# A change to a kernel

A Trainium2 kernel in raw Bass. Each change is traced through the code before it is run; then its result is given, and at the end why.

## The inputs

From the reference program:

~~~python
D_MODEL = 2048
BATCH = 1
SEQ = 256
DEPTH = 2
D_MIX = D_MODEL
D_POOL = D_MIX // 2
POOL_WINDOWS = (2, 4, 8, 16)
N_POOL_GROUPS = len(POOL_WINDOWS)
POOL_C = D_POOL // N_POOL_GROUPS
N_HEADS = 8
NOPE_DIM = 128
ROPE_DIM = 64
V_DIM = 128
D_ATT = N_HEADS * V_DIM
Q_LORA = D_MODEL // 4
KV_LORA = D_MODEL // 4
ROPE_THETA = 10000.0
Q_BLOCK = 128
D_IN = D_POOL + Q_LORA + KV_LORA + ROPE_DIM
D_FF = 5632
CONV_W = 3
PLE_DIM = 256
EPS = 1e-6
kernel_name = 'hybrid_pool_mla_convffn_ple'
_drawn_inputs = setup_inputs
def setup_inputs(seed: int = 0) -> dict:
    key = jax.random.key(seed)
    ks = jax.random.split(key, 24)
    f32 = jnp.float32
    def nrm(k, shape, fan_in):
        return jax.random.normal(k, shape, f32) * (fan_in ** -0.5)
    def gain(k, shape):
        return 1.0 + 0.02 * jax.random.normal(k, shape, f32)
    return {
        'x': jax.random.normal(ks[0], (BATCH, SEQ, D_MODEL), f32),
        'p': jax.random.normal(ks[1], (DEPTH, BATCH, SEQ, PLE_DIM), f32),
        'positions': jnp.broadcast_to(jnp.arange(SEQ, dtype=jnp.int32), (BATCH, SEQ)),
        'norm_mix_g': gain(ks[2], (DEPTH, D_MODEL)),
        'w_in': nrm(ks[3], (DEPTH, D_MODEL, D_IN), D_MODEL),
        'pool_w': nrm(ks[4], (DEPTH, N_POOL_GROUPS, POOL_C, POOL_C), POOL_C),
        'pool_scale': gain(ks[5], (DEPTH, D_POOL)),
        'q_norm_g': gain(ks[6], (DEPTH, Q_LORA)),
        'w_uq': nrm(ks[7], (DEPTH, Q_LORA, N_HEADS * (NOPE_DIM + ROPE_DIM)), Q_LORA),
        'kv_norm_g': gain(ks[8], (DEPTH, KV_LORA)),
        'w_ukv': nrm(ks[9], (DEPTH, KV_LORA, N_HEADS * (NOPE_DIM + V_DIM)), KV_LORA),
        'w_out': nrm(ks[10], (DEPTH, D_MIX, D_MODEL), D_MIX),
        'norm_ffn_g': gain(ks[11], (DEPTH, D_MODEL)),
        'w_up': nrm(ks[12], (DEPTH, D_MODEL, 2 * D_FF), D_MODEL),
        'conv_w': nrm(ks[13], (DEPTH, CONV_W, D_FF), CONV_W),
        'conv_b': 0.01 * jax.random.normal(ks[14], (DEPTH, D_FF), f32),
        'w_down': nrm(ks[15], (DEPTH, D_FF, D_MODEL), D_FF),
        'norm_ple_g': gain(ks[16], (DEPTH, D_MODEL)),
        'w_ple': nrm(ks[17], (DEPTH, PLE_DIM, D_MODEL), PLE_DIM),
        'w_ple_gate': nrm(ks[18], (DEPTH, D_MODEL, D_MODEL), D_MODEL),
        'final_norm_g': gain(ks[19], (D_MODEL,)),
    }
def setup_inputs(seed=0):
    import zlib
    import numpy as np
    out = dict(_drawn_inputs(seed))
    spreads = {}
    factors = {'norm_mix_g': 3.844,
     'pool_scale': 3.944,
     'q_norm_g': 8.0,
     'kv_norm_g': 8.0,
     'norm_ffn_g': 3.499,
     'conv_b': 8.0,
     'norm_ple_g': 8.0,
     'final_norm_g': 2.917}
    for name, (base, spread) in spreads.items():
        noise = np.random.default_rng([zlib.crc32(name.encode()), seed]).standard_normal(out[name].shape)
        drawn = base * np.exp(spread * noise) if base else spread * noise
        out[name] = __import__('jax').numpy.asarray(drawn.astype(out[name].dtype))
    for name, factor in factors.items():
        out[name] = (out[name] * factor).astype(out[name].dtype)
    return out
~~~

## The kernel

This version passes the check below. Parts that the changes do not touch are left out, as marked.

~~~python
from contextlib import ExitStack
import numpy as np
import concourse.bass as bass
from concourse import mybir
P = 128
F32 = mybir.dt.float32
F32R = mybir.dt.float32r
I32 = mybir.dt.int32
ACT = mybir.ActivationFunctionType
ALU = mybir.AluOpType
POOL_WINDOWS = (2, 4, 8, 16)
HEADS, NOPE, ROPE, VDIM = 8, 128, 64, 128
# ... lines 13 to 22 left out
BLK = 512
# ... lines 24 to 33 left out
def layer_plan(d_model, d_ff):
# ... lines 35 to 39 left out
    for name, n in (("cq", per_block), ("ckr", 6), ("pool", 2 * per_block), ("uq", 3),
                    ("ukv", 4), ("poolw", 1), ("out", n_blk * per_block), ("ffn", units * 3 * per_block),
# ... lines 42 to 45 left out
    for name, n in (("cq", 1), ("ckv", 1), ("kr", 1), ("pool", 2), ("qrope", 1), ("qnope", 2), ("knope", 2),
                    ("v", 2), ("poolw", 2), ("out", n_blk), ("ffn", 2 + ACC_UNIT * (units - 1) + n_blk),
# ... lines 48 to 51 left out
    for name, n in (("mix", kt // 2), ("cq", 2), ("kr", 1), ("ckv", 2), ("diff", 4), ("qrope", 2),
                    ("heads", 3 * HEADS), ("ffn_norm", kt // 2), ("rows", ROWS_JOBS), ("ffn", 4 + JOB_UNIT * (units - 1)),
# ... lines 54 to 71 left out
    for name, ends in (("out", (11, 15, 23, 31)), ("ffn", (7, 7)),
                       ("ple", (1, 1, 9, 17, 19, 19, 27, 35))):
        for i, m in enumerate(ends):
# ... lines 75 to 91 left out
def build(nc, x, p, positions, norm_mix_g, w_in, pool_w, pool_scale, q_norm_g, w_uq, kv_norm_g, w_ukv,
# ... lines 93 to 111 left out
    M_UNIT = 2 * CH["ffn"] + 4 * (KT // 4)
    M_DOWN = M_UNIT + (UNITS - 1) * UNIT_HALVES
    SCALE = float(NOPE + ROPE) ** -0.5
# ... lines 115 to 120 left out
    assert BLOCKS % 2 == 0 and JOBS % T_BANKS == 0 and JB["ffn"] % T_BANKS == 0 and BL["ffn"] % 2 == 0
    JS, JT, JY = head_jobs(JB["heads"])
    LAST = plan["last"]
    FFN_JOBS = JB["p"] - JB["ffn"]
    POOL_JOBS = 4
    TURNS = JOBS - POOL_JOBS - (ROWS_JOBS - 1) - FFN_JOBS - (P_JOBS - 1)
    def turned(l, job):
        n = job
        for name, skipped in (("diff", POOL_JOBS), ("rows", ROWS_JOBS - 1), ("ffn", FFN_JOBS), ("p", P_JOBS - 1)):
# ... lines 130 to 133 left out
    POOL_S = 3 * KT
    FKT = D_FF // P
    TAP = [POOL_S + PKT + t * FKT for t in range(3)]
# ... lines 137 to 141 left out
    with ExitStack() as ctx:
        def sb(name, shape, dt=F32, scope=ctx):
            return scope.enter_context(nc.sbuf_tensor(name, shape, dt))
        def sem(name):
            return ctx.enter_context(nc.semaphore(name))
# ... lines 147 to 149 left out
        rstd = {n: rstds[:, i, :] for i, n in enumerate(("mix", "q", "kv", "ffn", "ple", "final"))}
# ... lines 151 to 248 left out
        t_done = sem("t_done")
        x_landed = [sem(f"x_landed{i}") for i in range(N_BLK)]
        mix_landed = sem("mix_landed")
        rows_landed = sem("rows_landed")
        conv_landed = sem("conv_landed")
        lat_landed = sem("lat_landed")
        pos_landed = sem("pos_landed")
        p_landed = sem("p_landed")
        fin_landed = sem("fin_landed")
        stored = sem("stored")
        pool_setup = sem("pool_setup")
        dve_setup = sem("dve_setup")
        act_setup = sem("act_setup")
        prm_t = sem("prm_t")
        prm_ready = sem("prm_ready")
        h_ready = sem("h_ready")
        sq_done = sem("sq_done")
        sq_lat_done = sem("sq_lat_done")
        rstd_step = sem("rstd_step")
        rstd_done = sem("rstd_done")
        lat_norm = sem("lat_norm")
        hT_hi = sem("hT_hi")
        lat_hi = sem("lat_hi")
        kr_out = sem("kr_out")
        kr_step = sem("kr_step")
        kr_hi = sem("kr_hi")
        u_lo = sem("u_lo")
        win_step = sem("win_step")
        diff_done = sem("diff_done")
        diff_hi = sem("diff_hi")
        diff_lo = sem("diff_lo")
        qr_step = sem("qr_step")
        qr_hi = sem("qr_hi")
        qk_hi = sem("qk_hi")
        v_hi = sem("v_hi")
        ypool_hi = sem("ypool_hi")
        s_ready = sem("s_ready")
        e_done = sem("e_done")
        p_rec = sem("p_rec")
        p_norm = sem("p_norm")
        s_sum = sem("s_sum")
        pt_hi = sem("pt_hi")
        y_hi = sem("y_hi")
        rows_wide = sem("rows_wide")
        rows_done = sem("rows_done")
        gate_step = sem("gate_step")
        up_done = sem("up_done")
        gate_lo = sem("gate_lo")
        up_lo = sem("up_lo")
        conv_step = sem("conv_step")
        tap_done = sem("tap_done")
        h_taken = sem("h_taken")
        first_scaled = sem("first_scaled")
        first_added = sem("first_added")
        silu_done = sem("silu_done")
        conv_done = sem("conv_done")
        g_done = sem("g_done")
        g_hi = sem("g_hi")
        g_lo = sem("g_lo")
        p_hi = sem("p_hi")
        ple_step = sem("ple_step")
        fin_done = sem("fin_done")
        fin_gained = sem("fin_gained")
        fin_wide = sem("fin_wide")
        fin_step = sem("fin_step")
        fin_last = sem("fin_last")
        first_rows = sem("first_rows")
        h_part = sem("h_part")
        corners_zero = sem("corners_zero")
        corner_folded = sem("corner_folded")
        h_kept = sem("h_kept")
        s_step = sem("s_step")
        s_split_hi = sem("s_split_hi")
        s_split_lo = sem("s_split_lo")
        t_made = sem("t_made")
        staged = sem("staged")
        added = sem("added")
        stage_free = sem("stage_free")
        stage_seen = sem("stage_seen")
        sums = ((corner_b[:, 0], corner_b[:, 1], corner_b[:, 2], corner_b[:, 3]),
                (corner_3[:, 0], corner_3[:, 1], corner_3[:, 2], corner_4[:, :]))
        LAT_Q, LAT_KV = 0, LKT
        DIFF = 2 * LKT
        Q_T, K_T = 0, HEADS
        HJ = KT // 2
        SQ = N_BLK - 1
        STEPS = 4 + 2 + 2 + 4 + 5
        WIN_STEPS = 1 + 2 * (2 + 1) + sum(w.bit_length() for w in POOL_WINDOWS)
        def half_of(m):
            return m % HALF_SLOTS
        def span(m):
            i = m // 2 - CH["ckr"]
            n = LATE[i % len(LATE)] // 2 * LW if 0 <= i < 2 * len(LATE) else HALF
            return (m % 2) * n, n
        def block_ready(eng, l, b):
            eng.wait_ge(w_used, l * HALVES + (HALF_SLOTS + LAST[b] + 1))
        def halves_used(eng, l, m, w=None):
            base = l * HALVES if w is None else l * HALVES + w * UNIT_HALVES
            eng.wait_ge(w_used, base + (HALF_SLOTS + m + 1))
        def chunk_of(m):
            return m // 2 if m < M_DOWN else (m - EXTRA) // 2
        B11, B21, B22, T1, T3, T4, T2 = range(CORNERS)
        FORM_AT = 8
        BANKS_FIRST = ((3, 0), (1,), (2,))
        T_ORDER = (T1, T3, T2, T4)
        TAKEN = (B11, T1, T3, T2, T4)[0:TAKES]
        KEPT = (B21, B22, T4)[0:KEEPS]
# ... lines 356 to 513 left out
        def _(pool):
# ... lines 515 to 522 left out
            for i, value in enumerate((1.0 / D, 1.0 / LORA, EPS, -0.5, 0.5)):
# ... lines 524 to 544 left out
                pool.dma_start(prm_all[:, 0:L, c0:c0 + LKT], g.rearrange("l (p k) -> p l k", k=LKT)).then_inc(
                    lat_landed, 16)
            def factor(done, src, dst, n_terms, step0, halved=False):
                k = 0
                pool.wait_ge(rstd_done, done + 1)
                if src.shape[-1] == N_BLK and len(src.shape) == 3:
                    pool.tensor_tensor(part[:, :, :], src[:, :, 0:2], src[:, :, 2:4], ALU.add).then_inc(rstd_step, 1)
                    pool.wait_ge(rstd_step, step0 + 1)
                    pool.tensor_tensor(mean[:, :], part[:, :, 0], part[:, :, 1], ALU.add).then_inc(rstd_step, 1)
                    pool.wait_ge(rstd_step, step0 + 2)
                    k, src = 2, mean[:, :]
                pool.tensor_tensor(mean[:, :], src, consts[:, n_terms, :], ALU.mult).then_inc(rstd_step, 1)
                pool.wait_ge(rstd_step, step0 + k + 1)
                pool.tensor_tensor(mean[:, :], mean[:, :], consts[:, C_EPS, :], ALU.add).then_inc(rstd_step, 1)
                pool.wait_ge(rstd_step, step0 + k + 2)
                ins = pool.tensor_tensor(dst[:, :], mean[:, :], consts[:, C_POWER, :], ALU.pow)
                if halved:
                    ins.then_inc(rstd_step, 1)
                    pool.wait_ge(rstd_step, step0 + k + 3)
                    ins = pool.tensor_tensor(dst[:, :], dst[:, :], consts[:, C_HALF, :], ALU.mult)
                ins.then_inc(rstd_done, 1)
            p_v = p.rearrange("l o (t p) n -> l p (o t) n", p=P)
            pool.sem_inc(rstd_done, 1)
            pool.sem_inc(stage_free, 2)
            for l in range(L):
                pool.wait_ge(sq_done, TT * (3 * N_BLK * l + SQ + 2))
                factor(5 * l + 0, sumsq[:, :, :], rstd["mix"], C_D, STEPS * l)
                pool.wait_ge(sq_lat_done, 2 * TT * l + TT)
                factor(5 * l + 1, sumsq_lat[:, 0, :], rstd["q"], C_LORA, STEPS * l + 4)
                pool.wait_ge(sq_lat_done, 2 * TT * l + 2 * TT)
                factor(5 * l + 2, sumsq_lat[:, 1, :], rstd["kv"], C_LORA, STEPS * l + 6)
                pool.wait_ge(sq_done, TT * (3 * N_BLK * l + SQ + N_BLK + 2))
                factor(5 * l + 3, sumsq[:, :, :], rstd["ffn"], C_D, STEPS * l + 8)
                block_ready(pool, l, BL["ffn"])
                pool.dma_start(p_tok[:, :, :], p_v[bass.ds(l, 1)].rearrange("l p t n -> p (l t) n")).then_inc(
                    p_landed, 16)
                pool.memset(corner_b[:, :, :], 0.0).then_inc(corners_zero, 1)
                pool.memset(corner_3[:, :, :], 0.0).then_inc(corners_zero, 1)
                pool.memset(corner_4[:, :], 0.0).then_inc(corners_zero, 1)
                pool.wait_ge(corners_zero, 3 * l + 3)
                def products_added(v, second):
                    p1, p7, p6, p5 = sums[second]
                    for i, dst in enumerate((p1, p5, p7, p6)):
                        pool.wait_ge(staged, taken(l, v, second, i + 1))
                        pool.sem_inc(stage_seen, 1)
                        pool.dma_start(dst, stage[:, second, i, :], accum_op=ALU.add).then_inc(added, 16)
                    pool.wait_ge(added, 16 * TAKES * phases(l, v, second))
                    pool.sem_inc(stage_free, 1)
                with pool.Fori(1, UNITS - 1) as u:
                    products_added(u - 1, 0)
# ... lines 595 to 601 stand in the diff
                products_added(UNITS - 2, 1)
                pool.wait_ge(sq_done, TT * (3 * N_BLK * l + SQ + 2 * N_BLK + 2))
                factor(5 * l + 4, sumsq[:, :, :], rstd["ple"], C_D, STEPS * l + 12, halved=True)
            pool.wait_ge(h_ready, 3 * N_BLK * L)
            pool.dma_start(fin_g[:, :], final_norm_g.rearrange("(o n) -> o n", o=1).broadcast_to([P, D])).then_inc(
                fin_landed, 16)
            pool.wait_ge(fin_landed, 16)
            for j in range(N_BLK - 1):
                pool.wait_ge(h_ready, 3 * N_BLK * L + 1 + j)
                cols = slice(j * BLK, (j + 1) * BLK)
                pool.tensor_tensor(h_g[:, :, cols], h[:, :, cols],
                                   fin_g[:, cols].unsqueeze(1).broadcast_to([P, TT, BLK]), ALU.mult).then_inc(
                                       fin_gained, 1)
            pool.wait_ge(rstd_done, 5 * L + 1)
            pool.wait_ge(sq_done, TT * (3 * N_BLK * L + SQ + 1))
            k = STEPS * L
            for dst, a, b, op in ((part[:, :, 0], sumsq[:, :, 0], sumsq[:, :, 1], ALU.add),
                                  (part[:, :, 1], part[:, :, 0], sumsq[:, :, 2], ALU.add),
                                  (part[:, :, 0], part[:, :, 1], consts[:, C_D, :], ALU.mult),
                                  (part[:, :, 1], part[:, :, 0], consts[:, C_EPS, :], ALU.add)):
                pool.tensor_tensor(dst, a, b, op).then_inc(rstd_step, 1)
                k += 1
                pool.wait_ge(rstd_step, k)
            for t in range(TT):
                pool.wait_ge(fin_step, t + 1)
                pool.tensor_tensor(rstd["final"][:, t:t + 1], mean[:, t:t + 1], consts[:, C_POWER, t:t + 1],
                                   ALU.pow).then_inc(rstd_done, 1)
        @block.scalar
        def _(act):
            copy = nc.scalar.activation
            act.sem_inc(staged, TAKES)
            act.dma_start(rows_g[0:KT], norm_mix_g.rearrange("l (k p) -> k l p", p=P)).then_inc(mix_landed, 16)
            act.dma_start(h[:, :, 0:S], x_v[:, :, 0:S]).then_inc(x_landed[0], 16)
            act.dma_start(h[:, :, S:BLK], x_v[:, :, S:BLK]).then_inc(x_rest, 16)
            def split(l, m):
                c = chunk_of(m)
                if m % HALVES == 0:
                    act.wait_ge(first_landed, l * 16 + (m // HALVES * 16 + 16))
                elif l == 0 and m == 2:
                    act.wait_ge(second_landed, 16)
                else:
                    act.wait_ge(raw_landed[c % RAW_SLOTS],
                                l * (CHUNKS // RAW_SLOTS * 16) + (c // RAW_SLOTS * 16 + 16))
                act.wait_ge(w_used, l * HALVES + m + 1)
                at, n = span(m)
                copy(w_hi[:, half_of(m), 0:n], raw[:, c % RAW_SLOTS, at:at + n], ACT.Copy).then_inc(hi_done, 1)
            def steps(l, a, b):
                for m in range(a, b):
                    if l * HALVES + m + AHEAD < L * HALVES:
                        split(l, m + AHEAD)
            act.sem_inc(sq_done, TT)
            def gained(l, job, dst, kt, gain, done):
                act.wait_ge(t_ready, turned(l, job))
                for i in range(2):
                    ins = copy(dst[0][:, kt + i, :], tps[:, job % T_BANKS, i * S:(i + 1) * S], ACT.Copy,
                               scale=scalar_of(gain + i))
# ... lines 658 to 662 left out
            copy(w_hi[:, 0, 0:BLK], raw[:, 0, 0:BLK], ACT.Copy).then_inc(quarter_hi, 1)
# ... lines 664 to 666 left out
            copy(w_hi[:, 0, BLK:HALF], raw[:, 0, BLK:HALF], ACT.Copy).then_inc(hi_done, 1)
# ... lines 668 to 688 left out
            def last_tanh(l, t):
# ... lines 690 to 695 left out
                copy(sg[:, 1, t, :], acc[b % 2][:, t, :], ACT.Tanh, scale=rstd["ple"][:, t:t + 1]).then_inc(
                    acc_free[b % 2], 1)
            def whole(l, b, bank, dst, done):
                copy(dst, acc[b % 2][:, bank, :], ACT.Copy).then_inc(done, 1)
            for l in range(L):
# ... lines 701 to 725 left out
                def latent(i):
                    b = BL["cq"] + 2 * i
                    block_ready(act, l, b)
                    if i == 0:
                        act.wait_ge(rstd_done, 5 * l + 2)
                        for t in range(TT):
                            copy(lat[:, i, t, :], acc[b % 2][:, t, :], ACT.Copy,
                                 scale=rstd["mix"][:, t:t + 1]).then_inc(acc_free[b % 2], 1)
                    else:
                        for t in range(TT):
                            copy(kr_in[:, t, :], acc[b % 2][:, t, KVR:LW], ACT.Copy,
                                 scale=rstd["mix"][:, t:t + 1]).then_inc(kr_out, 1)
                        for t in range(TT):
                            copy(lat[:, i, t, LW:LORA], acc[b % 2][:, t, 0:KVR], ACT.Copy,
                                 scale=rstd["mix"][:, t:t + 1]).then_inc(acc_free[b % 2], 1)
# ... lines 741 to 755 left out
                for t in range(TT):
                    copy(lat[:, 1, t, 0:LW], acc[b % 2][:, t, 0:LW], ACT.Copy,
                         scale=rstd["mix"][:, t:t + 1]).then_inc(acc_free[b % 2], 1)
# ... lines 759 to 765 left out
                copy(k_hi[:, :], bank, ACT.Copy).then_inc(kr_hi, 1)
# ... lines 767 to 769 left out
                def pooled(i):
                    u = u_pool[i][:, :, PAD:PAD + S]
                    if i == 0:
                        for k in range(2):
                            b = BL["pool"] + k
                            block_ready(act, l, b)
                            copy(u[:, 2 * k:2 * k + 2, :], acc[b % 2][:, :, S:2 * S], ACT.Copy).then_inc(u_lo, 1)
                    else:
                        halves_used(act, l, 2 * CH["pool"] + 15)
                        copy(u[:, 0:3, :], tps[:, 1:4, S:2 * S], ACT.Copy).then_inc(u_lo, 1)
                        copy(u[:, 3, :], tps[:, 0, S:2 * S], ACT.Copy).then_inc(u_lo, 1)
                def diffs(i, k):
                    act.wait_ge(diff_done, 4 * l + 2 * i + k + 1)
                    kt = DIFF + 4 * i + 2 * k
                    copy(xb[0][:, kt:kt + 2, :], u_pool[i][:, 2 * k:2 * k + 2, PAD:PAD + S], ACT.Copy).then_inc(
# ... lines 785 to 792 left out
                def qk(b, kt, number=None):
# ... lines 794 to 797 left out
                    for k in range(2):
                        copy(xa[0][:, kt + 2 * k:kt + 2 * k + 2, :], acc[b % 2][:, k, :].rearrange(
                            "p (a b) -> p a b", b=S), ACT.Copy).then_inc(qk_hi, 1)
# ... lines 801 to 807 left out
                for i in range(2):
# ... lines 809 to 811 left out
                    copy(q_both[0:ROPE, 2 * i:2 * i + 2, 0, :], pair[0:ROPE], ACT.Copy)
                    copy(q_both[ROPE:P, 2 * i:2 * i + 2, 1, :], pair[ROPE:P], ACT.Copy).then_inc(qr_hi, 1)
# ... lines 814 to 827 left out
                def pool_rows(n):
                    b = BL["poolw"] + n
                    block_ready(act, l, b)
                    for k in range(4):
                        kt = 4 * n + k
                        copy(xb[0][:, kt, :], acc[b % 2][:, k // 2, (k % 2) * S:(k % 2 + 1) * S], ACT.Copy,
                             scale=scalar_of(POOL_S + kt)).then_inc(ypool_hi, 1)
                for i in range(HEADS + 2):
# ... lines 836 to 839 left out
                    if i >= 2:
                        act.wait_ge(t_ready, turned(l, JY[i - 2]))
                        copy(xb[0][:, PKT + i - 2, :], tps[:, JY[i - 2] % T_BANKS, 0:S], ACT.Copy).then_inc(y_hi, 1)
                    if 1 <= i <= HEADS:
                        act.wait_ge(t_ready, turned(l, JT[i - 1]))
                        copy(pt[0][:, :], tps[:, JT[i - 1] % T_BANKS, 0:3 * P], ACT.Copy).then_inc(pt_hi, 1)
                    if i < HEADS:
                        act.wait_ge(s_ready, HEADS * l + i + 1)
                        copy(prob[:, i % 2, 0:P], prob[:, i % 2, 0:P], ACT.Exp, bias=nmx[:, i % 2, 0:1],
                             scale=SCALE, accum_out=psums[:, i % 2, 0:1])
                        copy(prob[:, i % 2, P:3 * P], prob[:, i % 2, P:3 * P], ACT.Exp, bias=nmx[:, i % 2, 1:2],
                             scale=SCALE, accum_out=psums[:, i % 2, 1:2]).then_inc(e_done, 1)
                    if i == 1:
                        pool_rows(1)
                        steps(l, 50, 51)
                    elif 1 < i <= HEADS:
                        steps(l, 49 + i, 50 + i)
                def norm_job(job0, i, dst, gain):
                    gained(l, job0 + i, dst, 2 * i, gain + 2 * i, hT_hi)
                def out_job(j):
                    for i in (2 * j, 2 * j + 1):
                        norm_job(JB["ffn_norm"], i, xa, G_FFN)
                steps(l, 59, 66)
                squares(l, 0, 1)
                out_job(0)
                steps(l, 66, 70)
                squares(l, 1, 2)
                out_job(1)
                steps(l, 70, 78)
                squares(l, 2, 3)
                out_job(2)
                steps(l, 78, 86)
                squares(l, 3, 4)
                out_job(3)
                def split_u(v, n):
                    at, half = raw_half(n)
                    c = CH["ffn"] + 2 * (KT // 4) + at
                    m = M_UNIT + n
                    act.wait_ge(raw_landed[c % RAW_SLOTS], l * (CHUNKS // RAW_SLOTS * 16)
                                + v * (UNIT_CHUNKS // RAW_SLOTS * 16) + (c // RAW_SLOTS * 16 + 16))
                    if form_of(n) in T_ORDER:
                        act.wait_ge(t_made, made(l, v, n // PHASE, T_ORDER.index(form_of(n)) + 1))
                    act.wait_ge(w_used, l * HALVES + v * UNIT_HALVES + (m + 1))
                    copy(w_hi[:, half_of(m), :], raw[:, c % RAW_SLOTS, half * HALF:(half + 1) * HALF],
                         ACT.Copy).then_inc(hi_done, 1)
                def gate_low(used):
                    for k in range(2):
                        used()
                        copy(gate_f[:, 2 * k:2 * k + 2, :], acc[k][:, :, S:2 * S], ACT.Copy).then_inc(gate_lo, 1)
                def silu(u):
                    act.wait_ge(conv_done, UNITS * l + u + 1)
                    copy(gate_f[:, :, :], conv[:, :, :], ACT.Silu).then_inc(silu_done, 1)
                def up_low(u, used):
# ... lines 893 to 898 stand in the diff
                        copy(conv[:, ft, :], gate_f[:, ft, :], ACT.Identity,
                             bias=prm[:, bass.ds(4 * u + (BIAS + ft), 1)],
                             scale=prm[:, bass.ds(4 * u + (TAP[2] + ft), 1)]).then_inc(tap_done, 1)
                def first_unit():
                    m0 = 2 * CH["ffn"]
                    steps(l, m0 + 2, m0 + 9)
                    gate_low(lambda: block_ready(act, l, BL["ffn"]))
                    steps(l, m0 + 9, m0 + 11)
                    tap_2(0)
                    steps(l, m0 + 11, m0 + 13)
                    silu(0)
                    steps(l, m0 + 13, m0 + 17)
                def unit(u, v, ends):
                    def go(a, b):
                        for n in range(a, b):
                            split_u(v, n + AHEAD)
                    def take(second, k, bank, scale=1.0):
                        halves_used(act, l, M_UNIT + PHASE * second + FORM_AT + k, v)
                        if k == B11:
                            act.wait_ge(stage_free, phases(l, v, second))
                        copy(stage[:, second, TAKEN.index(k), :], bank, ACT.Copy, scale=scale).then_inc(staged, 1)
                    up_low(u - 1, lambda: halves_used(act, l, M_UNIT - 1, v))
                    go(1, 3)
                    act.wait_ge(g_done, UNITS * l + u)
                    copy(gt[0][:, :, :], conv[:, :, :], ACT.Copy).then_inc(g_hi, 1)
                    go(3, 5)
                    act.wait_ge(s_step, 4 * (UNITS - 1) * l + 4 * v + 4)
                    copy(s_hi[:, :, :, :].rearrange("p c k s -> p (c k s)"), up_f[:, :, :].rearrange("p a s -> p (a s)"),
                         ACT.Copy).then_inc(s_split_hi, 1)
                    go(5, 10)
                    take(0, B11, tps[:, 0, :])
                    go(10, 13)
                    take(0, T1, tps[:, 3, :])
                    go(13, 14)
                    take(0, T3, tps[:, 0, :])
                    go(14, 16)
                    take(0, T2, tps[:, 2, :])
                    gate_low(lambda: halves_used(act, l, M_UNIT + 7, v))
                    go(16, 18)
                    tap_2(u)
                    if not ends:
                        go(18, 23)
                        silu(u)
                        go(23, 25)
                        take(1, B11, acc[0][:, 0, :])
                        go(25, 28)
                        take(1, T1, acc[1][:, 1, :])
                        go(28, 29)
                        take(1, T3, acc[0][:, 0, :])
# ... lines 948 to 969 stand in the diff
                    take(1, T2, tps[:, 2, :])
                first_unit()
                with act.Fori(1, UNITS - 1) as u:
                    unit(u, u - 1, False)
                unit(UNITS - 1, UNITS - 2, True)
                d0 = M_DOWN
                def ple_job(j):
                    for i in (2 * j, 2 * j + 1):
                        norm_job(JB["ple_norm"], i, xb, G_PLE)
                steps(l, d0, d0 + 1)
                act.wait_ge(t_ready, turned(l, JB["p"]))
                copy(ppt[0][:, :, :].rearrange("p a b -> p (a b)"), tps[:, JB["p"] % T_BANKS, :], ACT.Copy).then_inc(
                    p_hi, 1)
                steps(l, d0 + 1, d0 + 3)
                e0 = d0 + 2 * N_BLK
                def pw_out(i):
                    for k in range(2):
                        b = BL["ple"] + 4 * i + k
                        if k == 0:
                            act.wait_ge(pair_ready, 5 * l + 4 + i)
                        else:
                            block_ready(act, l, b)
                        for t in range(TT):
                            copy(pw[:, i, t, k * BLK:(k + 1) * BLK], acc[b % 2][:, t, :], ACT.Copy).then_inc(
                                acc_free[b % 2], 1)
                def gate_tanh(j):
                    b = BL["ple"] + 2 + j + 2 * (j // 2)
                    if j < N_BLK - 1:
                        block_ready(act, l, b)
                    if j == 0:
                        act.wait_ge(rstd_done, 5 * l + 6)
                    if j >= 2:
                        act.wait_ge(h_ready, 3 * N_BLK * l + N_BLK + 2 * N_BLK + j - 1)
                    for t in range(TT):
                        if j == N_BLK - 1:
                            last_tanh(l, t)
                        else:
                            copy(sg[:, j % 2, t, :], acc[b % 2][:, t, :], ACT.Tanh,
                                 scale=rstd["ple"][:, t:t + 1]).then_inc(acc_free[b % 2], 1)
                for j in range(N_BLK - 1):
                    squares(l, j, N_BLK + j + 1)
                    if j % 2 == 0:
                        act.wait_ge(stage_free, phases(l, UNITS - 2, j // 2) + 2)
                    ple_job(j)
                    steps(l, d0 + 3 + 2 * j, d0 + 5 + 2 * j)
                squares(l, 3, 2 * N_BLK)
                steps(l, d0 + 9, e0 + 2)
                pw_out(0)
                ple_job(3)
                steps(l, e0 + 2, e0 + 12)
# ... lines 1020 to 1042 left out
            def scale_rows(t):
                act.wait_ge(rstd_done, 5 * L + 2 + t)
                act.wait_ge(fin_gained, 2)
                copy(h_g[:, t, 0:2 * BLK], h_g[:, t, 0:2 * BLK], ACT.Copy, scale=rstd["final"][:, t:t + 1]).then_inc(
# ... lines 1047 to 1059 left out
        def _(dve):
# ... lines 1061 to 1111 left out
            def angles():
# ... lines 1113 to 1119 left out
                for i in range(2):
                    step(dve.tensor_scalar(turns[:, i], ang[:, :, :], float(1.0 / (2.0 * np.pi)), 0.25 * i, ALU.mult,
                                           ALU.add))
                after()
                magic = 1.5 * 2.0 ** 23
                step(dve.tensor_scalar(turns[:, :], turns[:, :], magic, None, ALU.add))
# ... lines 1126 to 1131 left out
                for i in range(2):
                    step(dve.scalar_tensor_tensor(red[:, i], turns[:, i], -parts[0], ang[:, :, :], ALU.mult, ALU.add))
                after()
                for c in parts[1:]:
                    step(dve.scalar_tensor_tensor(red[:, :], turns[:, :], -c, red[:, :], ALU.mult, ALU.add))
                    after()
                step(dve.tensor_scalar(red[:, 1], red[:, 1], float(np.pi / 2), None, ALU.add))
# ... lines 1139 to 1149 left out
            for l in range(L):
# ... lines 1151 to 1166 left out
                def latent(i):
                    dve.wait_ge(rstd_done, 5 * l + 3 + i)
                    for t in range(TT):
                        ins = dve.tensor_scalar(lat[:, i, t, :], lat[:, i, t, :],
                                                rstd[("q", "kv")[i]][:, t:t + 1], None, ALU.mult)
# ... lines 1172 to 1192 left out
                dve.tensor_tensor(o2, o2, kr_tmp[:, 1], ALU.add).then_inc(kr_step, 1)
                dve.wait_ge(kr_step, 3 * l + 2)
                dve.wait_ge(rstd_done, 5 * l + 2)
                for t in range(TT):
                    dve.tensor_scalar(u_pool[1][:, t, PAD:PAD + P], ident[:, :], 0.0, rstd["mix"][:, t:t + 1], ALU.mult,
                                      ALU.add)
# ... lines 1199 to 1216 left out
                def pooled(i):
# ... lines 1218 to 1221 left out
                    for k in range(2):
# ... lines 1223 to 1229 left out
                        win_next(dve.tensor_tensor(u[:, tiles, :], bank, u[:, tiles, :], ALU.add))
# ... lines 1231 to 1239 left out
                def windows(i, k):
# ... lines 1241 to 1245 left out
                    while shift < w:
                        to = win[:, flip]
                        win_ready()
                        win_next(dve.tensor_tensor(to[:, :, PAD:PAD + S], src[:, :, PAD:PAD + S],
                                                   src[:, :, PAD - shift:PAD + S - shift], ALU.add))
# ... lines 1251 to 1278 left out
                for t in range(TT):
# ... lines 1280 to 1292 left out
                    dve.tensor_tensor(o2, o2, tmp[1], ALU.add).then_inc(qr_step, 1)
# ... lines 1294 to 1343 left out
                for i in range(HEADS + 2):
                    k = i % 2
                    if i < HEADS:
# ... lines 1347 to 1349 left out
                        dve.tensor_tensor(prob[:, k, 0:P], bank[:, P:2 * P], mask[:, P:2 * P], ALU.add).then_inc(
                            s_sum, 1)
                        dve.tensor_tensor_reduce(prob[:, k, P:3 * P], bank[:, 2 * P:4 * P], mask[:, :], 1.0, MASKED,
                                                 ALU.add, ALU.max, mx[:, k, 1:2])
                        dve.wait_ge(s_sum, HEADS * l + i + 1)
                        dve.tensor_tensor_reduce(prob[:, k, 0:P], bank[:, 0:P], prob[:, k, 0:P], 1.0, MASKED,
                                                 ALU.add, ALU.max, mx[:, k, 0:1]).then_inc(t_done, 1)
# ... lines 1357 to 1384 left out
                def add_block(l, b, j, kept=None):
                    block_ready(dve, l, b)
                    for t in range(TT):
                        hb = h[:, t, j * BLK:(j + 1) * BLK]
                        if b < BL["ffn"]:
                            ins = dve.tensor_tensor(hb, acc[b % 2][:, t, :], hb, ALU.add)
# ... lines 1391 to 1397 left out
                    dve.wait_ge(corner_folded, 8 * l + 4 * (j // 2) + 2 * (j % 2) + 2)
# ... lines 1399 to 1402 left out
                def by_token(dst, src, t):
                    return dve.scalar_tensor_tensor(dst, src, rstd["ffn"][:, t:t + 1], dst, ALU.mult, ALU.add)
# ... lines 1405 to 1423 left out
                def split_u(v, n):
                    at, half = raw_half(n)
                    slot = (CH["ffn"] + 2 * (KT // 4) + at) % RAW_SLOTS
# ... lines 1427 to 1431 left out
                def t_sum(v, second, k):
                    c = CH["ffn"] + 2 * (KT // 4) + PHASE_CHUNKS * second
# ... lines 1434 to 1443 left out
                def s_sums(v, k):
# ... lines 1445 to 1447 left out
                    dst, a, b, op = ((s_f[:, 1], a21, a22, ALU.add), (s_f[:, 2], a11, a21, ALU.subtract),
# ... lines 1449 to 1457 left out
                def gate_sum(u, k):
                    dve.wait_ge(gate_lo, 2 * UNITS * l + 2 * u + (k + 1))
                    dve.tensor_tensor(gate_f[:, 2 * k:2 * k + 2, :], acc[k][:, :, 0:S], gate_f[:, 2 * k:2 * k + 2, :],
                                      ALU.add).then_inc(gate_step, 1)
# ... lines 1462 to 1466 left out
                def tap_1(u):
                    for ft in range(4):
                        dve.wait_ge(tap_done, 4 * UNITS * l + 4 * u + (ft + 1))
                        dve.scalar_tensor_tensor(conv[:, ft, 1:S], gate_f[:, ft, 0:S - 1], tap(u, 1, ft), conv[:, ft, 1:S],
                                                 ALU.mult, ALU.add).then_inc(conv_step, 1)
                def tap_0(u):
                    for ft in range(4):
                        dve.wait_ge(conv_step, 4 * UNITS * l + 4 * u + (ft + 1))
                        ins = dve.scalar_tensor_tensor(conv[:, ft, 2:S], gate_f[:, ft, 0:S - 2], tap(u, 0, ft),
                                                       conv[:, ft, 2:S], ALU.mult, ALU.add)
                    ins.then_inc(conv_done, 1)
                def up_sum(u):
                    dve.wait_ge(up_lo, UNITS * l + u + 1)
                    dve.tensor_tensor(up_f[:, :, :], tps[:, :, 0:S], up_f[:, :, :], ALU.add).then_inc(up_done, 1)
# ... lines 1481 to 1485 left out
                def first_unit():
                    m0 = 2 * CH["ffn"]
                    def rows_spread():
                        dve.wait_ge(rstd_done, 5 * l + 5)
                        for t in range(TT):
                            ins = dve.tensor_scalar(up_f[:, t, 0:P], ident[:, :], 0.0, rstd["ffn"][:, t:t + 1],
                                                    ALU.mult, ALU.add)
                        ins.then_inc(rows_wide, 1)
                    def rows_kept():
                        dve.wait_ge(t_ready, turned(l, JB["rows"]))
                        dve.tensor_copy(rstd_row[:, :], tps[:, JB["rows"] % T_BANKS, 0:S]).then_inc(t_done, ROWS_JOBS)
                        dve.wait_ge(t_done, JOBS * l + (JB["ffn"] + T_BANKS))
# ... lines 1498 to 1514 left out
                def corners_summed(second, k):
                    p1, p7, p6, p5 = sums[second]
                    dst, src = ((p6, p1), (p7, p6), (p6, p5), (p5, p7))[k]
                    if k == 0:
                        dve.wait_ge(stage_free, phases(l, UNITS - 2, second) + 2)
                    else:
                        dve.wait_ge(corner_folded, 8 * l + 4 * second + k)
                    dve.tensor_tensor(dst, dst, src, ALU.add).then_inc(corner_folded, 1)
                def unit(u, v, ends):
                    def go(a, b):
                        for n in range(a, b):
                            split_u(v, n + AHEAD)
# ... lines 1527 to 1565 left out
                    go(18, 19)
                    tap_0(u)
                    go(19, 20)
                    t_sum(v, 1, 1)
                    if ends:
                        corners_summed(0, 0)
                        corners_summed(0, 1)
                    t_sum(v, 1, 2)
                    go(20, 22)
                    t_sum(v, 1, 3)
                    t_sum(v, 1, 4)
                    if ends:
                        corners_summed(0, 2)
                        corners_summed(0, 3)
                    if not ends:
                        go(22, 26)
                        from_bank(1, B21, acc[0][:, 1, :])
                        go(26, 27)
                        from_bank(1, B22, acc[1][:, 0, :])
                        go(27, 29)
                        from_bank(1, T4, acc[0][:, 1, :])
                        go(29, 30)
                        return
                    go(22, 23)
                    up_sum(u)
                    go(23, 24)
                    gated(u)
                    go(24, 26)
                    dve.wait_ge(g_hi, UNITS * l + UNITS)
                    lo(xa[1][:, 0:4, :], conv[:, :, :], xa[0][:, 0:4, :]).then_inc(g_lo, 1)
                    go(26, 27)
                    from_bank(1, B21, acc[1][:, 0, :])
                    from_bank(1, B22, acc[1][:, 1, :])
                    go(27, 28)
                    from_bank(1, T4, tps[:, 1, :])
                    go(28, 30)
                first_unit()
                with dve.Fori(1, UNITS - 1) as u:
                    unit(u, u - 1, False)
                unit(UNITS - 1, UNITS - 2, True)
                d0 = M_DOWN
                e0 = d0 + 2 * N_BLK
                bd = BL["ple"] - N_BLK
                def ple_job(j):
                    for i in (2 * j, 2 * j + 1):
                        gained(l, JB["ple_norm"] + i, xb, 2 * i, G_PLE + 2 * i, hT_hi, 3 * HJ * l + 2 * HJ + i + 1)
                steps(l, d0, d0 + 1)
                dve.wait_ge(p_hi, l + 1)
                two = lambda x: x[:, :, :].rearrange("p a b -> p (a b)")
                lo(two(ppt[1]), tps[:, JB["p"] % T_BANKS, :], two(ppt[0])).then_inc(t_done, P_JOBS)
# ... lines 1616 to 1623 stand in the diff
                        corners_summed(1, 0)
                        corners_summed(1, 1)
                        add_block(l, bd + 2, 2, (p1, p7))
                        corners_summed(1, 2)
                        corners_summed(1, 3)
                        add_block(l, bd + 3, 3, (p6, p5))
                    steps(l, d0 + 2 + 2 * j, d0 + 3 + 2 * j)
                    ple_job(j)
                    steps(l, d0 + 3 + 2 * j, d0 + 4 + 2 * j)
                def last_gain(t, cols):
                    dve.wait_ge(fin_landed, 16)
                    dve.tensor_tensor(h_g[:, t, cols], h[:, t, cols], fin_g[:, cols], ALU.mult).then_inc(fin_last, 1)
                def mean_of(t):
                    dve.wait_ge(sq_done, TT * (3 * N_BLK * L + SQ + 1) + t + 1)
                    dve.wait_ge(rstd_step, STEPS * L + 4)
                    dve.scalar_tensor_tensor(mean[:, t:t + 1], sumsq[:, t, SQ:SQ + 1], 1.0 / D, part[:, t:t + 1, 1],
                                             ALU.mult, ALU.add).then_inc(fin_step, 1)
                def scaled(t, cols):
                    dve.wait_ge(rstd_done, 5 * L + 2 + t)
                    dve.wait_ge(fin_gained, N_BLK - 1)
                    dve.wait_ge(fin_last, t + 1)
                    dve.tensor_scalar(h_g[:, t, cols], h_g[:, t, cols], rstd["final"][:, t:t + 1], None,
                                      ALU.mult).then_inc(fin_done, 1)
                def gate(j):
                    b = BL["ple"] + 2 + j + 2 * (j // 2)
                    if j < N_BLK - 1:
                        dve.wait_ge(acc_free[b % 2], BLOCKS * l + 2 * (b // 2 + 2))
                    if j % 2 == 0:
                        bp = BL["ple"] + 4 * (j // 2) + 1
                        dve.wait_ge(acc_free[bp % 2], BLOCKS * l + 2 * (bp // 2 + 2))
                    pj = slice((j % 2) * BLK, (j % 2 + 1) * BLK)
                    def opened(t):
                        sgt = sg[:, j % 2, t, :]
                        dve.scalar_tensor_tensor(sgt, sgt, 1.0, pw[:, j // 2, t, pj], ALU.add,
                                                 ALU.mult).then_inc(ple_step, 1)
                    def added(t):
                        hb = h[:, t, j * BLK:(j + 1) * BLK]
                        dve.wait_ge(ple_step, TT * N_BLK * l + TT * j + t + 1)
                        return dve.scalar_tensor_tensor(hb, sg[:, j % 2, t, :], 0.5, hb, ALU.mult, ALU.add)
                    if j < N_BLK - 1:
                        for t in range(TT):
                            opened(t)
                        for t in range(TT):
                            ins = added(t)
                    elif l < L - 1:
                        for t in range(TT):
                            dve.wait_ge(acc_free[b % 2], BLOCKS * l + (2 * (b // 2 + 1) + t + 1))
                            opened(t)
                            ins = added(t)
                            if t < TT - 1:
# ... lines 1674 to 1707 left out
        def _(pe):
# ... lines 1709 to 1808 left out
            for l in range(L):
# ... lines 1810 to 2111 left out
                def first_unit():
                    m0 = 2 * CH["ffn"]
                    bank_of = gate_bank(BL["ffn"], None)
# ... lines 2115 to 2126 left out
                    by_rows(m0 + 8, up_bank(JB["ffn"], None), 0, 8)
# ... lines 2128 to 2157 left out
                def unit(u, v, ends):
                    b0, j0 = BL["ffn"] + 2, JB["ffn"] + 4
# ... lines 2160 to 2314 left out
~~~

## The check

Each version is built for the chip and then run in the instruction-level simulator with its race detector on. The run must end, and the outputs must be finite and agree with the reference within bounds. A version can fail by a data race, a semaphore race, a deadlock, NaN or inf, wrong values, a read of memory that it has not written, or a refusal by the build. The simulator fills memory that was never written with NaN and refuses most reads of bytes that still belong to an earlier tile. The race detector takes semaphore waits and drains, with what follows from them, as order. Queue order serves between TensorE's matmuls and transposes, except in the row-tile case below; on another engine it does not order a compute instruction's write after an earlier compute instruction's read, whatever the distance. It also counts as data races, when nothing orders them, two engines on one PSUM bank and 32-partition quadrant, reads included; two matmuls from different row tiles of one tiling mode into one bank and quadrant; and two Pool instructions in which different Q7 cores both read or both write the same 16 partitions, the cores being counted from each operand's start partition. A wait on an engine's compute instruction covers its earlier compute instructions. Most reads of SBUF or PSUM bytes last written under another tensor's name are refused, padding included.

## Change 1, to the kernel above

~~~diff
--- before.py
+++ after.py
@@ -595,7 +595,7 @@
                     products_added(u - 1, 1)
                 products_added(UNITS - 2, 0)
                 p1, p7, p6, p5 = sums[0]
-                for k, (held, t, j) in enumerate(((p1, 0, 0), (p6, 0, 1), (p7, 1, 0), (p5, 1, 1))):
+                for k, (held, t, j) in enumerate(((p1, 0, 0), (p7, 1, 0), (p6, 0, 1), (p5, 1, 1))):
                     pool.wait_ge(first_scaled, 4 * l + k + 1)
                     pool.sem_inc(stage_seen, 1)
                     pool.dma_start(h[:, t, j * BLK:(j + 1) * BLK], held, accum_op=ALU.add).then_inc(first_added, 16)
@@ -893,6 +893,11 @@
                     used()
                     act.wait_ge(conv_done, UNITS * l + u + 1)
                     copy(up_f[:, :, :], tps[:, :, S:2 * S], ACT.Copy).then_inc(up_lo, 1)
+                def first_scaled_by_token(j):
+                    p1, p7, p6, p5 = sums[0]
+                    act.wait_ge(corner_folded, 8 * l + 4)
+                    for t, held in enumerate(((p1, p7), (p6, p5))[j]):
+                        copy(held, held, ACT.Copy, scale=rstd["ffn"][:, t:t + 1]).then_inc(first_scaled, 1)
                 def tap_2(u):
                     act.wait_ge(gate_step, 3 * UNITS * l + 3 * u + 3)
                     for ft in range(4):
@@ -948,22 +953,19 @@
                         go(29, 31)
                         take(1, T2, acc[1][:, 0, :])
                         return
-                    go(18, 20)
-                    p1, p7, p6, p5 = sums[0]
-                    for k, (held, t) in enumerate(((p1, 0), (p6, 0), (p7, 1), (p5, 1))):
-                        go(20 + k, 21 + k)
-                        if k == 0:
-                            silu(u)
-                        act.wait_ge(corner_folded, 8 * l + (1, 3, 4, 4)[k])
-                        copy(held, held, ACT.Copy, scale=rstd["ffn"][:, t:t + 1]).then_inc(first_scaled, 1)
+                    go(18, 23)
+                    silu(u)
+                    go(23, 24)
                     up_low(u, lambda: halves_used(act, l, M_UNIT + PHASE + 7, v))
                     go(24, 25)
                     take(1, B11, acc[0][:, 0, :])
+                    first_scaled_by_token(0)
                     go(25, 26)
                     act.wait_ge(g_done, UNITS * l + UNITS)
                     copy(xa[0][:, 0:4, :], conv[:, :, :], ACT.Copy).then_inc(g_hi, 1)
                     go(26, 28)
                     take(1, T1, acc[0][:, 1, :])
+                    first_scaled_by_token(1)
                     go(28, 29)
                     take(1, T3, tps[:, 0, :])
                     go(29, 30)
@@ -1616,8 +1618,7 @@
                 steps(l, d0 + 1, d0 + 2)
                 for j in range(N_BLK):
                     if j < 2:
-                        if j == 0:
-                            dve.wait_ge(first_added, 64 * l + 64)
+                        dve.wait_ge(first_added, 64 * l + 32 * j + 32)
                         add_block(l, bd + j, j)
                     elif j == 2:
                         p1, p7, p6, p5 = sums[1]
~~~

### Trace

1. The hunks in order.
 - Pool, line 598: the order of the four accumulating DMAs into `h` changes from p1, p6, p7, p5 to p1, p7, p6, p5. It touches `first_scaled`, `stage_seen`, `first_added`, `h` and the corner buffers.
 - ACT: a new helper `first_scaled_by_token(j)` scales two corner sums in place. It waits on `corner_folded` and increments `first_scaled`.
 - ACT, tail of `unit` with `ends`: the old loop of four scalings goes. `silu(u)` moves from after `go(20, 21)` to after `go(18, 23)`. The helper is called after `take(1, B11, ...)` and after `take(1, T1, ...)`.
 - DVE, down-projection loop: one wait for `64 * l + 64` at j = 0 becomes a wait for `64 * l + 32 * j + 32` at j = 0 and j = 1.

2. Pairing of data and number. `sums[0]` unpacks as p1, p7, p6, p5. The helper with j = 0 scales p1 by column t = 0 and p7 by t = 1; with j = 1 it scales p6 by t = 0 and p5 by t = 1. Pool issues (p1, t 0, block 0), (p7, t 1, block 0), (p6, t 0, block 1), (p5, t 1, block 1). The old code also gave p1 and p6 token tile 0, and p7 and p5 tile 1. Values and destinations agree, and `first_scaled` value 4l+k+1 matches the k-th ACT copy in the new order.

3. Are the sums final when scaled? `corners_summed(0, k)` runs p6 += p1, p7 += p6, p6 += p5, p5 += p7, with `corner_folded` rising by 1 each time. The new wait is `8 * l + 4`, which is after all four folds, so none of them can still read p1 or write p7. It is at least as strong as each of the removed waits 1, 3, 4, 4. The copies are in place on SBUF with a per-partition scale, and their bytes were set by `pool.memset` and the accumulating DMAs under the same names. That closes reads and operand legality.

4. Does ACT now block someone it depends on? The folds on DVE stand after `go(19, 20)` and after `t_sum(v, 1, 4)`. Fold 0 waits for `stage_free`, which Pool raises at the end of `products_added(UNITS - 2, 0)`, before Pool's wait on `first_scaled`. The second phase needs `products_added(UNITS - 2, 1)`, which Pool reaches only after `first_scaled` 4l+4, hence after ACT's `take(1, T1, ...)`. The printed waits of the takes up to T1 are on `halves_used` and, for B11, on `stage_free` at `phases(l, v, 1)`. The body of `phases` is left out. Its printed uses, with the initial `sem_inc(stage_free, 2)` and the `+ 2` in the fold wait, fit a count that needs the release of the preceding trip. On that reading the printed lines show no cycle. No printed line waits on `stage_seen`; readers in left-out lines, if there are any, cannot be followed.

5. Moved `silu`. The old calls covered go indices 18 to 24; the new ones cover 18 to 23 and then 23 to 24, the same set in order. `silu(u)` waits for `conv_done`, raised in DVE's `tap_0(u)` after its `go(18, 19)`. `up_low` follows and carries its own wait on `conv_done`. The body of `gated`, which uses the silu result, is left out, but DVE calls it after `go(22, 23)` and `up_sum(u)`, and `up_sum` already needs `up_lo`, which ACT raises after the silu in both versions. The order of silu, then up_low, is kept.

6. Now the split wait. Pool's loop is:
 `pool.wait_ge(first_scaled, 4 * l + k + 1)`, `pool.sem_inc(stage_seen, 1)`, `pool.dma_start(...).then_inc(first_added, 16)`.
 For l = 0 the four DMAs bring `first_added` to a total of 64. No Pool line between the DMAs waits on `first_added`. DMA k = 2 waits only for ACT's third scaling, not for DMA 0 or 1 to land.

7. Who waits? DVE at j = 0 now waits for 32 and then calls `add_block(l, bd, 0)`, which reads and writes `h[:, t, 0:512]` for both token tiles. It means to wait for DMAs 0 and 1. Could DMAs 2 and 3 contribute to that 32? Suppose DMA 0 has posted all 16, DMA 1 has posted 12 and DMA 2 has posted 4: the sum is 32, while shares of p7 into `h[:, 1, 0:512]` are still in flight. The Trainium skill's DMA page says that a DMA's engines finish independently, each posting its own +1, that nothing orders DMAs across the 16 engines, and that two DMAs in flight on one semaphore can let a wait pass before the earlier one has fully landed.

8. Does something else separate the pairs? ACT's second call comes after `go(25, 26)`, a wait on `g_done`, `go(26, 28)` and a take. These delay DMA 2 but do not wait for DMA 0 or 1. The printed `first_added` waits are on DVE only, and DVE reaches them after `unit(UNITS - 1, ...)` has finished. Pool's next completion wait, `pool.wait_ge(added, 16 * TAKES * phases(...))` in `products_added(UNITS - 2, 1)`, is on another semaphore and follows the issue of DMA 3. Nothing printed keeps DMAs 2 and 3 from being in flight beside DMAs 0 and 1, so the suspicion stands.

9. The other trips. At j = 1, l = 0 the wait is 64, the full total, which only all four completions can reach. At l = 1, j = 0 the wait is 96 out of 128, and the same mixture is possible among that layer's four DMAs; earlier layers are complete, since j = 1 of layer 0 waited for 64. The removed single wait was on the full total, so every byte had landed. `products_added` likewise waits only at its group's full total.

10. Weighing. Pairing, fold order, go ranges and operand legality close on printed lines. The deadlock question closes as far as those lines reach. What remains is the wait for 32 (96 in layer 1) on a semaphore that four mutually unordered DMAs increment: different sets of increments can meet it. The same gap leaves DVE's access to `h` block 0 unordered with DMA 1's accumulate, but the ambiguous wait is its root and is met at the wait itself, before the access. The forecast is a semaphore race on `first_added` at j = 0 of the first layer.

Verdict before the run: it fails with a semaphore race (chance of passing: 7 in 100).

### Result

The version failed with a semaphore race.

~~~text
SemaphoreRace: DVE (I-4944) waits for semaphore $174 first_added >= 32, which can be met by Pool (I-1003) (incremented it to 16), Pool (I-1006) (incremented it to 32) and also by Pool (I-1009) (incremented it to 48), Pool (I-1012) (incremented it to 64): on hardware the wait may pass after either.
~~~

## Trying a fix

Step 7 found this: DVE I-4944's wait for 32, meant for Pool I-1003 and I-1006, can also be met by I-1009 and I-1012. The last two DMAs must be issued only after the first two have completed; one Pool wait at k = 2 supplies that and needs no second semaphore.

~~~diff
--- before.py
+++ after.py
@@ -597,4 +597,6 @@
                 p1, p7, p6, p5 = sums[0]
                 for k, (held, t, j) in enumerate(((p1, 0, 0), (p7, 1, 0), (p6, 0, 1), (p5, 1, 1))):
+                    if k == 2:
+                        pool.wait_ge(first_added, 64 * l + 32)
                     pool.wait_ge(first_scaled, 4 * l + k + 1)
                     pool.sem_inc(stage_seen, 1)
~~~

Pool's wait for 32 (96 in layer 1) counts DMAs 0 and 1 only, and DMAs 2 and 3 are issued behind it. Their increments then follow both the ones DVE's wait counts, so that wait has one meaning. The first pair needs nothing from Pool after issue, so no cycle is visible. Left-out waits on `stage_seen`, if there are any, or a fault hidden by the first one, remain a small risk. Chance of passing: 90 in 100.

The patched version passed the check.

The run confirms that the added wait removes the race and that no other fault shows in the check; the patched version was not run on a chip. DVE's early start on block 0 is kept. The patch adds more order than needed: the p6 and p5 DMAs can no longer overlap the first pair. A semaphore per block would keep that overlap, so "must be issued only after the first two have completed" was stricter than the rule: on the shared semaphore, issue ordered after DVE's wait would do as well. "counts DMAs 0 and 1 only" fails for 96, which includes layer 0's 64.

## Why change 1 failed

The Trainium skill's DMA page gives the rule: up to 16 engines post +1 each as they finish, and nothing orders DMAs across engines. Before the change, DVE waited for a layer's full total, which has no such mixture. A chip could give wrong values too (not run): `add_block` reads and rewrites block 0 of `h` while an accumulate into it may still be in flight, and either write can be lost.

The trace in hindsight. The forecast was right, and steps 6 to 8 decided it. The result settles that the ACT delays before the p6 and p5 scalings do not separate the pairs. Step 4's no-cycle reading rested on the left-out body of `phases`, and step 5's on that of `gated`; the patched version passes with the changed ACT lines kept, so no deadlock follows from the moved scalings. The data race on block 0 of `h` named in step 10 has the same root, and the patched version does not have it. The wait for 96 in layer 1 is not in the message; the patch covers it by the same line.

To carry over. When a wait for the full total of several DMAs on one semaphore is cut to a partial count, check that the later DMAs are issued only after that count is reached or the wait has passed; otherwise each awaited group needs its own semaphore.
